# A change to a kernel

A Trainium2 kernel in raw Bass. Each change is traced through the code before it is run; then its result is given, and at the end why.

## The inputs

From the reference program:

~~~python
D_MODEL = 1024
BATCH = 1
SEQ = 1024
DEPTH = 1
N_MIXERS = 2
N_MEM = 256
MIX_WIDTH = 3 * D_MODEL // 4
MEM_HEADS = 4
MEM_HEAD_DIM = D_MODEL // 16
MEM_WIDTH = MEM_HEADS * MEM_HEAD_DIM
CHUNK = 64
GLA_HEADS = 4
GLA_KEY_WIDTH = D_MODEL // 2
GLA_DK = GLA_KEY_WIDTH // GLA_HEADS
GLA_DV = MIX_WIDTH // GLA_HEADS
GLA_GATE_RANK = 16
GLA_GATE_NORMALIZER = 16.0
GLA_IN_WIDTH = 2 * GLA_KEY_WIDTH + 2 * MIX_WIDTH + GLA_GATE_RANK + MEM_WIDTH
HG_EXPAND = 128
HG_HEADS = MIX_WIDTH // HG_EXPAND
HG_DK = HG_EXPAND
HG_DV = MIX_WIDTH // HG_HEADS
HG_IN_WIDTH = 4 * MIX_WIDTH + MEM_WIDTH
N_GROUPS = 4
EXPERTS_PER_GROUP = 4
N_EXPERTS = N_GROUPS * EXPERTS_PER_GROUP
EXPERT_FF = 256
TOP_K_IN_GROUP = 2
NORM_EPS = 1e-6
kernel_name = 'hybrid_gla_hgrn2_memxattn_hmoe'
_drawn_inputs = setup_inputs
def setup_inputs(seed: int = 0) -> dict:
    key = jax.random.key(seed)
    ks = jax.random.split(key, 24)
    n_gla = (DEPTH + N_MIXERS - 1) // N_MIXERS
    n_hg = DEPTH // N_MIXERS
    def nrm(k, shape, scale):
        return jax.random.normal(k, shape, jnp.float32) * scale
    def gain(k, shape):
        return 1.0 + 0.02 * jax.random.normal(k, shape, jnp.float32)
    return {
        'x': nrm(ks[0], (BATCH, SEQ, D_MODEL), 1.0),
        'mem': nrm(ks[1], (BATCH, N_MEM, D_MODEL), 1.0),
        'mix_norm': gain(ks[2], (DEPTH, D_MODEL)),
        'ffn_norm': gain(ks[3], (DEPTH, D_MODEL)),
        'mem_norm': gain(ks[4], (DEPTH, D_MODEL)),
        'final_norm': gain(ks[5], (D_MODEL,)),
        'gla_w_in': nrm(ks[6], (n_gla, D_MODEL, GLA_IN_WIDTH), D_MODEL ** -0.5),
        'gla_w_gate_up': nrm(ks[7], (n_gla, GLA_GATE_RANK, GLA_KEY_WIDTH), GLA_GATE_RANK ** -0.5),
        'gla_b_gate': nrm(ks[8], (n_gla, GLA_KEY_WIDTH), 0.1),
        'gla_out_norm': gain(ks[9], (n_gla, GLA_DV)),
        'hg_w_in': nrm(ks[10], (n_hg, D_MODEL, HG_IN_WIDTH), D_MODEL ** -0.5),
        'hg_lower_bounds': nrm(ks[11], (DEPTH, MIX_WIDTH), 0.1),
        'hg_out_norm': gain(ks[12], (n_hg, HG_DV)),
        'w_mem_kv': nrm(ks[13], (DEPTH, D_MODEL, 2 * MEM_WIDTH), D_MODEL ** -0.5),
        'w_out': nrm(ks[14], (DEPTH, MIX_WIDTH + MEM_WIDTH, D_MODEL), (MIX_WIDTH + MEM_WIDTH) ** -0.5),
        'w_group': nrm(ks[15], (DEPTH, D_MODEL, N_GROUPS), D_MODEL ** -0.5),
        'b_group': nrm(ks[16], (DEPTH, N_GROUPS), 0.01),
        'w_router': nrm(ks[17], (DEPTH, D_MODEL, N_EXPERTS), D_MODEL ** -0.5),
        'b_router': nrm(ks[18], (DEPTH, N_EXPERTS), 0.01),
        'w_up': nrm(ks[19], (DEPTH, N_EXPERTS, D_MODEL, 2 * EXPERT_FF), D_MODEL ** -0.5),
        'w_down': nrm(ks[20], (DEPTH, N_EXPERTS, EXPERT_FF, D_MODEL), EXPERT_FF ** -0.5),
    }
def setup_inputs(seed=0):
    import zlib
    import numpy as np
    out = dict(_drawn_inputs(seed))
    spreads = {}
    factors = {'mem_norm': 8.0,
     'final_norm': 7.313,
     'gla_out_norm': 16.558,
     'b_group': 36.59,
     'b_router': 51.831,
     'ffn_norm': 7.44,
     'gla_b_gate': 2.939}
    for name, (base, spread) in spreads.items():
        noise = np.random.default_rng([zlib.crc32(name.encode()), seed]).standard_normal(out[name].shape)
        drawn = base * np.exp(spread * noise) if base else spread * noise
        out[name] = __import__('jax').numpy.asarray(drawn.astype(out[name].dtype))
    for name, factor in factors.items():
        out[name] = (out[name] * factor).astype(out[name].dtype)
    return out
~~~

## The kernel

This version passes the check below. Parts that the changes do not touch are left out, as marked.

~~~python
from contextlib import ExitStack
import concourse.bass as bass
from concourse import mybir
P = 128
class Chain:
    def __init__(self, eng, sem):
        self.eng, self.sem, self.base, self.n, self.turn, self.per = eng, sem, 0, 0, 0, 0
    def link(self, ins):
        ins.then_inc(self.sem, 1)
        self.n += 1
        self.eng.wait_ge(self.sem, self.turn * self.per + (self.base + self.n))
    def enter(self, turn, per):
        self.turn, self.per = turn, per
    def leave(self, turns):
        assert self.n - self.start == self.per, (self.n - self.start, self.per)
# ... lines 16 to 19 left out
def hybrid_layer(nc, x, mem, mix_norm, ffn_norm, mem_norm, final_norm, gla_w_in, gla_w_gate_up,
# ... lines 21 to 25 left out
    ds = bass.ds
    T, D = x.shape[1], x.shape[2]
    N_MEM = mem.shape[1]
    TILES, KD = T // P, D // P
    HEADS = 4
    KEY = gla_w_gate_up.shape[2]
# ... lines 32 to 40 left out
    EXPERTS = w_router.shape[2]
    PER = EXPERTS // GROUPS
    FF = w_down.shape[2]
    KF = FF // P
# ... lines 45 to 50 left out
    PAIRS = ((T * CHOICES + EXPERTS * (P - 1)) // P + 1) // 2
    BLOCKS = 2 * PAIRS
    COLS = BLOCKS + 2
    assert DK == P and KD == 8 and T % 512 == 0 and D == 1024
# ... lines 55 to 59 left out
    h_dram = nc.dram_tensor("h_rows", [T, D], f32, kind="Internal").ap()
    u_dram = nc.dram_tensor("u_rows", [T, D], f32, kind="Internal").ap()
    y_dram = nc.dram_tensor("y_rows", [BLOCKS * P, D], f32, kind="Internal").ap()
    with ExitStack() as ctx:
# ... lines 64 to 69 left out
        def later(name, base, at, shape):
            return nc.alloc_sbuf_tensor_at(name, shape, f32r, offset=base + 4 * at)
        region_a_base = (nc.sbuf_base + 31) // 32 * 32
        region_a = sb("region_a", [P, KD * T])
        ring_base = (nc.sbuf_base + 31) // 32 * 32
        ring = sb("weight_ring", [P, 2, KD, 512])
# ... lines 76 to 79 left out
        work_base = (nc.sbuf_base + 31) // 32 * 32
# ... lines 81 to 91 left out
        w_route = sb("w_route", [P, KD, GROUPS + EXPERTS])
        b_route = sb("b_route", [P, GROUPS + EXPERTS])
        logits = sb("logits", [P, TILES, GROUPS + EXPERTS])
# ... lines 95 to 104 left out
        HK, UNIT = KD // 2, 256
        assert ring_base == region_a_base + 4 * KD * T
        xT = later("xT_parts", region_a_base, 0, [P, 2, KD, T])
        memT = later("memT_parts", acts_base, 20480, [P, 2, KD, N_MEM])
        pieces = later("weight_pieces", work_base, 0, [P, 2, 2, HK, UNIT])
# ... lines 110 to 123 left out
        uT = region_a[:, 2048:3072].rearrange("p (k t) -> p k t", k=KD)
        catT = region_a[:, 3072:4096].rearrange("p (k t) -> p k t", k=KD)
# ... lines 126 to 158 left out
        zeros_built, y_cleared = sem("zeros_built"), sem("y_cleared")
# ... lines 160 to 162 left out
        raw_loaded, part_high = sems("raw_loaded", 3), sems("part_high", 3)
        part_low_dve, part_low_pool, part_used = sems("part_low_dve", 3), sems("part_low_pool", 3), sems("part_used", 3)
# ... lines 165 to 174 left out
        UNITS = [("mem_k", w_kv, 0, MEMW), ("mem_v", w_kv, MEMW, MEMW), ("rank", w_in, 2 * KEY + 2 * MIX, P),
                 ("mem_q", w_in, 2 * KEY + 2 * MIX + RANK, MEMW), ("k", w_in, KEY, UNIT), ("k", w_in, KEY + UNIT, UNIT),
                 ("q", w_in, 0, UNIT), ("q", w_in, UNIT, UNIT)]
        FIRST_VG, ALL_UNITS = len(UNITS), len(UNITS) + 2 * MIX // UNIT
        FIRST_K = 4
        assert MEMW == N_MEM == UNIT and T == 1024 and HEADS == 4
        def kind_of(n):
            return UNITS[n][0] if isinstance(n, int) and n < FIRST_VG else "vg"
        def banks_of(n):
            return {"mem_k": (0, 1), "mem_v": (2, 3), "rank": (0, 1)}.get(kind_of(n), (0, 1, 2, 3))
        def fills(n, b):
            if isinstance(n, int):
# ... lines 187 to 190 left out
        def gate_at(n, kh):
            m = (n - FIRST_K) * 2 + kh if isinstance(n, int) else -1
# ... lines 193 to 200 left out
        def vg_columns(n):
            at = (n - FIRST_VG) * UNIT
            return slice(at, at + UNIT) if isinstance(n, int) else ds(at, UNIT)
        def unit_result(n, b):
            bank, kind = psum[4 + b], kind_of(n)
            g, half = b // 2, slice(b % 2 * 512, b % 2 * 512 + 512)
# ... lines 207 to 219 left out
        w_out_half = [ring[:, 0, :, :], ring[:, 1, :, :]]
        USES = [4, 4, 3, 3, 3, 3, 2, 3]
        rt = region_a
        def small(at, *dims):
            n = 1
            for d in dims:
                n *= d
            v = rt[:, at:at + n]
            if len(dims) == 2:
                return v.rearrange("p (a b) -> p a b", a=dims[0])
            if len(dims) == 3:
# ... lines 231 to 242 stand in the diff
        y_rows = [region_a[:, 6272:6272 + D], qk[:, :, :, :].rearrange("p a h t -> p (a h t)")]
        silu = [mix[:, :, :].rearrange("p h d -> p (h d)")[:, u * FF:(u + 1) * FF] for u in range(2)]
        hid = [gate[:, :, :].rearrange("p h d -> p (h d)")[:, u * FF:(u + 1) * FF] for u in range(2)]
        final_gain = region_a[:, 3200:4224]
        y_a, y_b, h_in, o_out = (acts[:, n * DEEP * D:(n + 1) * DEEP * D].rearrange("p (u n) -> p u n", u=DEEP) for n in range(4))
        f_stat = acts[:, 4 * DEEP * D:4 * DEEP * D + 3 * DEEP]
        f_sum, f_mean, f_inv = (f_stat[:, n * DEEP:(n + 1) * DEEP] for n in range(3))
        G, E, TG, TE = GROUPS, EXPERTS, TILES * GROUPS, TILES * EXPERTS
        g_max, e_top, e_second = small(0, TILES), small(8, TILES), small(16, TILES)
        g_prob, w_first, w_sec, seen = small(24, TILES), small(32, TILES), small(40, TILES), small(48, TILES)
        g_exp, g_hot = small(64, TILES, G), small(96, TILES, G)
# ... lines 254 to 283 left out
        def at_tile(t):
            return slice(t * P, t * P + P) if isinstance(t, int) else ds(t * P, P)
        def one_tile(t):
            return slice(t, t + 1) if isinstance(t, int) else ds(t, 1)
        def hold(eng, sem, value):
            if not (isinstance(value, int) and value <= 0):
                eng.wait_ge(sem, value)
        XT = TILES + MTILES
        assert TILES % 4 == 0 and MTILES == 2
# ... lines 293 to 302 left out
        def is_mem(g):
            return isinstance(g, int) and g == TILES // 4
# ... lines 305 to 315 left out
                    step(g, u)
        def is_zero(v):
            return isinstance(v, int) and v == 0
        def ahead(i, u):
            return (i + u, 1 - u)
        def behind(i, u):
            return (i - (1 - u), 1 - u)
        def number(i, u):
            return i * 2 + u
        FIXED = EXPERTS // 2
        def plan_of(eng, i, u):
# ... lines 327 to 332 stand in the diff
        def all_pairs(eng, step):
            for u in range(2):
                step(0, u)
            with eng.Fori(1, FIXED) as i:
                for u in range(2):
                    step(i, u)
            extra = eng.value_load(extra_pairs[0:1, E - 1:E], min_val=0, max_val=PAIRS - FIXED)
            with eng.Fori(0, PAIRS - FIXED) as g:
                with eng.If(extra > g):
                    for u in range(2):
                        step(g + FIXED, u)
# ... lines 344 to 346 left out
        def _(sp):
            def load_tile(g, u):
                n = g * 4 + u
                hold(sp, norm_ready, n - 3)
                src = mem[0, u * P:(u + 1) * P, :] if is_mem(g) else x[0, at_tile(n), :]
                sp.dma_start(x_in[:, u, :], src).then_inc(x_loaded[u], 16)
                if is_zero(g) and u == 0:
                    load_gains()
            def load_gains():
                sp.dma_start(mix_gain, mix_norm[0:1, :].partition_broadcast(P).rearrange("p a n -> p (a n)")).then_inc(gains_loaded, 16)
                sp.dma_start(mem_gain, mem_norm[0:1, :].partition_broadcast(P).rearrange("p a n -> p (a n)")).then_inc(gains_loaded, 16)
            def load_unit_piece(n, kh):
                rows_k = slice(kh * HK, (kh + 1) * HK)
                hold(sp, piece_low[kh], n)
                if kind_of(n) != "vg":
                    _, src, at, width = UNITS[n]
                    cols_n = slice(at, at + width)
                else:
                    src, width, at = w_in, UNIT, (n - FIRST_VG) * UNIT + 2 * KEY
                    cols_n = slice(at, at + UNIT) if isinstance(n, int) else ds(at, UNIT)
                sp.dma_start(raw_pieces[:, kh, :, 0:width], src[:, rows_k, cols_n]).then_inc(piece_loaded[kh], 16)
            norm_tiles(load_tile)(sp)
# ... lines 369 to 371 left out
            all_units(sp, load_unit)
            for b in range(4):
                sp.wait_ge(job_filled[b], fills(ALL_UNITS, b))
            sp.dma_start(ffn_gain, ffn_norm[0:1, :].partition_broadcast(P).rearrange("p a n -> p (a n)")).then_inc(ffn_gain_loaded, 16)
            for n in range(2):
                sp.dma_start(ring[:, n, :, :], w_o[:, :, n * 512:(n + 1) * 512]).then_inc(w_out_loaded, 16)
            sp.wait_ge(zeros_built, 1)
            CLEAR = (BLOCKS - EXPERTS) * P // TILES
            assert CLEAR % P == 0
            with sp.Fori(0, TILES) as t:
                rows_of_y = y_dram[ds(t * CLEAR + EXPERTS * P, CLEAR), :].rearrange("(p b) (a n) -> p (b a) n", p=P, n=256)
                sp.dma_start(rows_of_y, zeros.unsqueeze(1).to_broadcast([P, CLEAR // P * (D // 256), 256])).then_inc(y_cleared, 16)
                sp.wait_ge(h_stored, t * 16)
                sp.wait_ge(u_ready, t)
                sp.dma_start(h_tile, x[0, ds(t * P, P), :]).then_inc(x_tile_loaded, 16)
                sp.wait_ge(drained[3], t * 3 + 3)
                sp.dma_start(h_dram[ds(t * P, P), :], h_tile).then_inc(h_stored, 16)
                sp.wait_ge(u_ready, t + 1)
# ... lines 390 to 409 stand in the diff
                sp.wait_ge(y_stored[u], more * 16 + 16 * FIXED)
            sp.wait_ge(tables_ready, 1)
            sp.dma_start(final_gain, final_norm.rearrange("(a n) -> a n", a=1).partition_broadcast(P).rearrange("p a n -> p (a n)")).then_inc(final_gain_loaded, 16)
            def load_h(g, u):
                hold(sp, out_ready, g * DEEP - DEEP + u + 1 if not is_zero(g) else 0)
                t = g * DEEP + u
                sp.dma_start(h_in[:, u, :], h_dram[at_tile(t), :]).then_inc(h_loaded[u], 16)
            def store_out(g, u):
                t = g * DEEP + u
                sp.wait_ge(out_ready, t + 1)
                sp.dma_start(out[0, at_tile(t), :], o_out[:, u, :]).then_inc(out_stored[u], 16)
            for u in range(DEEP):
                load_h(0, u)
            with sp.Fori(1, TILES // DEEP) as g:
# ... lines 424 to 428 left out
            for u in range(DEEP):
                sp.wait_ge(out_stored[u], 16 * (TILES // DEEP))
        @block.gpsimd
        def _(pool):
# ... lines 433 to 453 left out
            def rms(dst, mean, src, width):
                c.link(pool.tensor_tensor(mean, src, eps[:, 0:width], ALU.add))
                return pool.tensor_tensor(dst, mean, minus_half[:, 0:width], ALU.pow)
# ... lines 457 to 476 left out
            def exponent(t, f):
                bt = bT[:, :, at_tile(t)]
                hold(pool, fac_used[f % 3], t * 3 + f // 3)
                if f == 0:
                    f0 = fac[:, 0, :].rearrange("p (h t) -> p h t", h=HEADS)
                    pool.tensor_tensor(f0, bt[:, :, P - 1:P].to_broadcast([P, HEADS, P]), bt, ALU.subtract).then_inc(arg_ready, 1)
# ... lines 483 to 487 left out
                pool.tensor_tensor(fh[:, :, :, 0, :], mid, bh[:, :, :, 0, :], ALU.subtract)
                pool.tensor_tensor(fh[:, :, :, 1, :], bh[:, :, :, 1, :], mid, ALU.subtract).then_inc(arg_ready, 1)
# ... lines 490 to 529 left out
            c.link(pool.iota(iota_i[:, 0:P], [[1, P]], base=0, channel_multiplier=0))
            c.link(pool.tensor_copy(row_iota, iota_i[:, 0:P]))
            c.link(pool.tensor_copy(block_iota, iota_i[:, 0:COLS]))
            c.link(pool.tensor_scalar(expert_base, iota_i[:, 0:E], float(P), None, ALU.mult))
            c.link(pool.iota(iota_i[:, 0:TILES], [[P, TILES]], base=0, channel_multiplier=1))
            pool.tensor_copy(token_id, iota_i[:, 0:TILES]).then_inc(ones_built, 1)
            pool.wait_ge(tables_ready, 1)
            def gather(i, u):
                j = number(i, u)
                pool.tensor_copy(idx_tile[:, u:u + 1], token_table[:, slice(j, j + 1) if isinstance(j, int) else ds(j, 1)]).then_inc(idx_ready, 1)
                wait_apart((idx_ready, j + 1))
                pool.indirect_dma_start(rows[u], None, u_dram, bass.IndirectOffsetOnAxis(idx_tile[:, u:u + 1], 0)).then_inc(gathered[u], 16)
# ... lines 542 to 548 stand in the diff
                pool.wait_ge(gathered[u], (i + 1) * 16)
                pool.wait_ge(rows_filled[1], number(i, u) + 1)
                gather(i + 1, u)
                with pool.If(next_first > 0):
                    for p in range(2):
                        split_low(e + 1, p)
                if is_zero(number(i, u)):
                    split_low(0, 2)
                else:
                    with pool.If(first > 0):
                        split_low(e, 2)
            for u in range(2):
                gather(0, u)
            for p in range(2):
                split_low(0, p)
# ... lines 564 to 567 left out
            def gather_y(g, u):
                t = g * DEEP + u
                if not is_zero(g):
# ... lines 571 to 592 left out
        def _(act):
            def square_tile(g, u):
                act.wait_ge(x_loaded[u], g * 16 + 16)
                act.activation(junk[:, u, :], x_in[:, u, :], ACT.Square, scale=D ** -0.5, accum_out=sumsq[:, u:u + 1]).then_inc(sumsq_ready, 1)
            def evac_high(g, u):
                n = g * 4 + u
                for b in range(2):
                    act.wait_ge(x_transposed, n * 2 + (b + 1))
                    act.activation(transposed_tile(g, u)[:, 0, 4 * b:4 * b + 4, :], cols(2 * (u % 2) + b, 512, 4), ACT.Copy).then_inc(xT_high, 1)
            def tile_act(g, u):
                square_tile(g, u)
                if not (is_zero(g) and u == 0):
# ... lines 605 to 609 left out
            def split_high(n, kh):
                act.wait_ge(piece_loaded[kh], n * 16 + 16)
                if kh == 0:
                    hold(act, first_piece_used, n)
                elif not is_zero(n):
                    b = banks_of(n - 1)[-1]
                    act.wait_ge(job_filled[b], fills(n, b))
                w = width_of(n)
                act.activation(pieces[:, kh, 0, :, 0:w], raw_pieces[:, kh, :, 0:w], ACT.Copy).then_inc(piece_high[kh], 1)
# ... lines 619 to 628 left out
            def unit_act(n):
                for kh in range(2):
                    if not (isinstance(n, int) and n == ALL_UNITS - 1 and kh == 1):
                        split_high(*next_piece(n, kh))
                    if gate_at(n, kh) is not None:
                        gate_log_term(gate_at(n, kh))
                for b in banks_of(n):
                    if b % 2 == 0:
                        act.wait_ge(job_filled[b], fills(n, b) + 1)
                        dst, src, scale = unit_result(n, b)
                        act.activation(dst, src, ACT.Copy, scale=scale).then_inc(job_drained[b], 1)
                if isinstance(n, int) and n == FIRST_VG - 1:
# ... lines 641 to 643 left out
            split_high(0, 0)
# ... lines 645 to 657 left out
            def mix_act(t, s, ahead=True):
# ... lines 659 to 664 left out
                if t is not None:
# ... lines 666 to 668 left out
                    act.activation(k_decayedT[:, :, :], heads_of(6), ACT.Copy).then_inc(drained[6], 1)
# ... lines 670 to 681 left out
                if s is not None:
                    act.wait_ge(filled[7], s * 3 + 1)
                    hold(act, filled[3], s * 3)
                    act.activation(catT[:, 0:4, :], heads_of(7), ACT.Copy).then_inc(drained[7], 1)
                if t is not None:
# ... lines 687 to 693 left out
                    act.activation(probsT[:, 2:4, :, :].rearrange("p h m t -> p (h m) t"), heads_of(5), ACT.Copy).then_inc(drained[5], 1)
# ... lines 695 to 697 left out
                if s is not None:
# ... lines 699 to 701 left out
                    act.activation(u_tile, h_tile, ACT.Square, scale=D ** -0.5, accum_out=h_sumsq).then_inc(h_sumsq_ready, 1)
                    act.wait_ge(filled[7], s * 3 + 2)
                    act.activation(uT[:, 0:4, :], heads_of(7), ACT.Copy).then_inc(drained[7], 1)
                if t is not None and ahead:
                    factor(t + 1, 3)
            for f in (0, 2, 3):
                factor(0, f)
            mix_act(0, None)
            with act.Fori(1, TILES - 1) as t:
                mix_act(t, t - 1)
            mix_act(TILES - 1, TILES - 2, ahead=False)
            mix_act(None, TILES - 1)
            act.wait_ge(exp_arg, 1)
            act.activation(g_exp, g_exp, ACT.Exp).then_inc(exp_done, 1)
            act.wait_ge(exp_arg, 2)
            act.activation(w_sec, w_sec, ACT.Exp).then_inc(exp_done, 1)
# ... lines 718 to 724 stand in the diff
                    act.activation(rowsT[u][:, 0, 4 * b:4 * b + 4, :], heads_of(b), ACT.Copy).then_inc(rowsT_high[b], 1)
            def store_y(i, u):
                j = number(i, u)
                act.wait_ge(y_left, j + 1)
                act.wait_ge(y_right, j + 1)
                act.dma_start(y_dram[ds(j * P, P) if not isinstance(j, int) else slice(j * P, (j + 1) * P), :], y_rows[u]).then_inc(y_stored[u], 16)
            def hidT_split_high(i, u):
                act.wait_ge(hidT_filled, number(i, u) + 1)
                act.activation(hidT[:, u, 0, :, :], cols(3, KF * P, KF), ACT.Copy).then_inc(hidT_high, 1)
            def y_left_half(i, u):
                act.wait_ge(part_used[2], number(i, u) + 1)
                hold(act, y_stored[u], i * 16)
                act.activation(y_rows[u][:, 0:512], psum[4][:, :], ACT.Copy).then_inc(y_left, 1)
            def step_act(i, u):
                before, first, next_first = plan_of(act, i, u)
                e = before + first
                j = number(i, u)
# ... lines 742 to 751 stand in the diff
                if is_zero(number(i, u)):
                    split_high(0, 2, 0)
                else:
                    with act.If(first > 0):
                        split_high(e, 2, j - 1)
                if not is_zero(i):
                    store_y(i - 1, u)
            for p in range(2):
                split_high(0, p, 0)
            act.wait_ge(tables_ready, 1)
            rows_high(0, 0)
# ... lines 763 to 769 left out
            def square_sum(g, u):
                act.wait_ge(sum_ready, g * (2 * DEEP) + (2 * u + 2))
                if not is_zero(g):
                    act.wait_ge(out_stored[u], g * 16)
                act.activation(o_out[:, u, :], h_in[:, u, :], ACT.Square, scale=D ** -0.5, accum_out=f_sum[:, u:u + 1]).then_inc(f_sumsq, 1)
            final_tiles(act, square_sum)
        @block.vector
        def _(dve):
# ... lines 778 to 790 left out
            def evac_low(g, u):
                n = g * 4 + u
                dst = transposed_tile(g, u)
                for b in range(2):
                    dve.wait_ge(xT_high, n * 2 + (b + 1))
                    part = slice(4 * b, 4 * b + 4)
                    ins = dve.tensor_tensor(dst[:, 1, part, :], cols(2 * (u % 2) + b, 512, 4), dst[:, 0, part, :].bitcast(f32), ALU.subtract)
                ins.then_inc(xT_low, 1)
            def tile_dve(g, u):
                norm_tile(g, u)
                if not (is_zero(g) and u == 0):
# ... lines 802 to 812 left out
            def piece_split_low(n, kh):
                dve.wait_ge(piece_high[kh], n + 1)
                w = UNITS[n][3] if kind_of(n) != "vg" else UNIT
                dve.tensor_tensor(pieces[:, kh, 1, :, 0:w], raw_pieces[:, kh, :, 0:w], pieces[:, kh, 0, :, 0:w].bitcast(f32), ALU.subtract).then_inc(piece_low[kh], 1)
            def gate_sum(m):
# ... lines 818 to 824 left out
                for q in range(4):
                    part = slice(q * P, (q + 1) * P)
                    ins = dve.tensor_tensor_scan(bT[:, h, s * 512 + q * P:s * 512 + (q + 1) * P], min_term[u][:, part],
                                                 log_term[u][:, part], 0.0, ALU.add, ALU.subtract)
                ins.then_inc(gate_summed[u], 1)
            def unit_dve(n):
                for kh in range(2):
                    if not (isinstance(n, int) and n == ALL_UNITS - 1 and kh == 1):
# ... lines 833 to 835 left out
                for b in banks_of(n):
                    if b % 2 == 1:
                        dve.wait_ge(job_filled[b], fills(n, b) + 1)
                        dst, src, scale = unit_result(n, b)
                        dve.tensor_scalar(dst, src, scale, None, ALU.mult).then_inc(job_drained[b], 1)
# ... lines 841 to 848 left out
            def heads_done(t):
                return 0 if isinstance(t, int) and t == 0 else (t - 1) * 3 + 1
            def level(t, lvl):
                f, s = lvl + 2, (P // 2) >> lvl
                dve.wait_ge(exp_ready, t * 9 + (f + 1 if f > 3 else f))
                hold(dve, filled[lvl % 2], t * 4 + lvl // 2)
                fh = fac[:, f % 3, :].rearrange("p (h b a s) -> p h b a s", h=HEADS, a=2, s=s)
                oh = qk[:, lvl % 2, :, :].rearrange("p h (b a s) -> p h b a s", a=2, s=s)
                kh = kT[:, :, at_tile(t)].rearrange("p h (b a s) -> p h b a s", a=2, s=s)
                qh = qT[:, :, at_tile(t)].rearrange("p h (b a s) -> p h b a s", a=2, s=s)
                dve.tensor_tensor(oh[:, :, :, 0, :], kh[:, :, :, 0, :], fh[:, :, :, 0, :], ALU.mult)
                dve.tensor_tensor(oh[:, :, :, 1, :], qh[:, :, :, 1, :], fh[:, :, :, 1, :], ALU.mult).then_inc(fac_used[f % 3], 1)
            def keep(t, lvl):
                before = (filled[2], heads_done(t)) if lvl == 0 else (drained[(lvl - 1) % 2], t * 4 + ((lvl - 1) // 2 + 1))
                wait_apart((filled[lvl % 2], t * 4 + (lvl // 2 + 1)), before)
                mask = masks[:, lvl:lvl + 1, :].to_broadcast([P, HEADS, P])
                dve.copy_predicated(scoresT[:, :, :], mask, heads_of(lvl % 2)).then_inc(drained[lvl % 2], 1)
            fac_heads = [fac[:, f, :].rearrange("p (h t) -> p h t", h=HEADS) for f in range(2)]
            def start_tile(t):
                dve.wait_ge(exp_ready, t * 9 + 1)
                hold(dve, filled[6], t * 2)
                dve.tensor_tensor(k_decayed[:, :, :], kT[:, :, at_tile(t)], fac_heads[0], ALU.mult).then_inc(fac_used[0], 1)
# ... lines 871 to 877 stand in the diff
                if s is not None:
                    for b in (4, 5):
                        dve.wait_ge(filled[b], s * 3 + 3)
                    for b in (2, 3):
                        dve.wait_ge(filled[b], s * 3 + 1)
                    dve.wait_ge(decay_ready, s + 1)
                    for h in range(HEADS):
                        ins = dve.scalar_tensor_tensor(state[:, h, :], state[:, h, :], decay_all[:, h:h + 1],
                                                       cols(4 + h // 2, 2 * DV, 2)[:, h % 2, :], ALU.mult, ALU.add)
                        if h % 2:
                            ins.then_inc(drained[4 + h // 2], 1)
                    dve.wait_ge(o_sq_ready, s + 1)
# ... lines 890 to 895 stand in the diff
                if s is not None:
                    dve.wait_ge(o_rstd_ready, s + 1)
                    hold(dve, filled[3], s * 3)
                    for b in (3, 2):
                        dve.tensor_tensor(mix[:, 2 * (b - 2):2 * (b - 1), :], cols(b, 2 * DV, 2),
                                          o_rstd[:, 2 * (b - 2):2 * (b - 1)].unsqueeze(2).to_broadcast([P, 2, DV]), ALU.mult).then_inc(drained[b], 1)
                if t is not None:
                    hold(dve, drained[5], t * 3)
                    for b in (4, 5):
                        dve.wait_ge(filled[b], t * 3 + 1)
                        c.link(dve.tensor_reduce(neg_max[:, 2 * (b - 4):2 * (b - 3)], cols(b, 512, 2), AX.X, ALU.max, negate=True))
                    dve.tensor_scalar(neg_max, neg_max, M_SCALE, None, ALU.mult).then_inc(negmax_ready, 1)
                    keep(t, 0)
                    level(t, 2)
# ... lines 910 to 912 left out
                if t is not None:
                    keep(t, 1)
                    level(t, 3)
                    keep(t, 2)
                    level(t, 4)
# ... lines 918 to 922 left out
                    level(t, 5)
                    keep(t, 4)
                    level(t, 6)
# ... lines 926 to 933 left out
                if s is not None:
                    dve.wait_ge(x_tile_loaded, s * 16 + 16)
                    for b in (2, 3):
                        dve.wait_ge(filled[b], s * 3 + b)
                        half = slice((b - 2) * 512, (b - 1) * 512)
# ... lines 939 to 979 left out
            dve.tensor_tensor(g_exp, gl, g_max.unsqueeze(2).to_broadcast(wide), ALU.subtract).then_inc(exp_arg, 1)
# ... lines 981 to 988 left out
            dve.tensor_tensor(w_sec, e_second, e_top, ALU.subtract).then_inc(exp_arg, 1)
# ... lines 990 to 1012 left out
            c.link(dve.tensor_tensor(code_high, extra_upto, extra, ALU.subtract))
# ... lines 1014 to 1032 left out
            now, after, before = expert_f[:, 1:COLS], expert_f[:, 2:COLS + 1], expert_f[:, 0:COLS - 1]
            c.link(dve.tensor_tensor(plan_f, after, now, ALU.not_equal))
            c.link(dve.scalar_tensor_tensor(plan_f, before, 2.0, plan_f, ALU.mult, ALU.add))
            c.link(dve.tensor_tensor(plan_first, now, before, ALU.not_equal))
# ... lines 1037 to 1039 left out
            c.link(dve.tensor_copy(extra_pairs, code_low))
            c.link(dve.tensor_scalar(extra_pairs, extra_pairs, 1, None, ALU.logical_shift_right))
            for n in range(2 * TILES):
                u = n % 2
                if n >= 2:
                    dve.wait_ge(hot_used, n - 1)
                choice, t = n // TILES, n % TILES
                c.link(dve.tensor_scalar(row_hot[u], row_iota, row_f[:, choice, t:t + 1], None, ALU.is_equal))
                dve.tensor_scalar(block_hot[u], block_iota, block_f[:, choice, t:t + 1], token_id[:, t:t + 1],
                                  ALU.is_equal, ALU.mult).then_inc(hot_ready, 1)
            dve.wait_ge(table_filled, 1)
            dve.tensor_copy(token_table, psum[2][:, 0:COLS]).then_inc(tables_ready, 1)
# ... lines 1052 to 1058 stand in the diff
                    ins = dve.tensor_tensor(rowsT[u][:, 1, 4 * b:4 * b + 4, :], heads_of(b), rowsT[u][:, 0, 4 * b:4 * b + 4, :].bitcast(f32), ALU.subtract)
                ins.then_inc(rowsT_low, 1)
            def hidT_split_low(i, u):
                dve.wait_ge(hidT_high, number(i, u) + 1)
                dve.tensor_tensor(hidT[:, u, 1, :, :], cols(3, KF * P, KF), hidT[:, u, 0, :, :].bitcast(f32), ALU.subtract).then_inc(hidT_low, 1)
            def y_right_half(i, u):
                dve.wait_ge(part_used[2], number(i, u) + 1)
                hold(dve, y_stored[u], i * 16)
                dve.tensor_copy(y_rows[u][:, 512:1024], psum[5][:, :]).then_inc(y_right, 1)
            def step_dve(i, u):
                before, first, next_first = plan_of(dve, i, u)
                e = before + first
# ... lines 1071 to 1080 stand in the diff
                if is_zero(number(i, u)):
                    split_low(0, 2)
                else:
                    with dve.If(first > 0):
                        split_low(e, 2)
            dve.wait_ge(tables_ready, 1)
            for p in range(2):
                split_low(0, p)
            rows_low(0, 0)
            more = all_pairs(dve, step_dve)
            last = more + (FIXED - 1)
# ... lines 1092 to 1108 left out
            def final_step(g, u):
# ... lines 1110 to 1112 left out
                elif not is_zero(g):
# ... lines 1114 to 1117 left out
        def _(pe):
            pe.wait_ge(ident_built, 1)
            def turn(dst, src, inc=None):
                ins = pe.transpose(dst, src, ident[:, :])
                if inc is not None:
                    ins.then_inc(inc, 1)
            def transpose_tile(g, u):
# ... lines 1125 to 1127 left out
                for k in range(KD):
# ... lines 1129 to 1140 left out
            def products(n, kh, b):
                bank, kind = psum[4 + b], kind_of(n)
                g, half = b // 2, slice(b % 2 * 512, b % 2 * 512 + 512)
# ... lines 1144 to 1147 left out
                if kind == "mem_k":
                    return [(bank[:, 0:N_MEM], w(slice(b * P, (b + 1) * P)), x(slice(0, N_MEM), memT))]
                if kind == "mem_v":
                    return [(bank[:, 0:MEMW], x(slice((b - 2) * P, (b - 1) * P), memT), w(slice(0, MEMW)))]
                if kind == "rank":
                    return [(bank[:, :], w(slice(0, P)), x(half))]
                if kind != "vg":
                    return [(bank[:, :], w(slice(g * P, (g + 1) * P)), x(half))]
                return [(cols(4 + b, 512, 2)[:, e, :], x(slice((2 * b + e) * P, (2 * b + e + 1) * P)), w(slice(0, UNIT))) for e in range(2)]
# ... lines 1157 to 1183 left out
            def out_projection(s):
# ... lines 1185 to 1188 left out
                for b in (2, 3):
                    for k in range(KD):
                        ins = pe.matmul(psum[b][:, :], catT[:, k, :], w_out_half[b - 2][:, k, :], start=(k == 0), stop=(k == KD - 1))
                        if k == KD - 1:
                            ins.then_inc(filled[b], 1)
                        yield
            def mix_pe(t, s):
                mix_flat = mix[:, :, :].rearrange("p h d -> p (h d)")
                if t is not None:
# ... lines 1198 to 1203 left out
                    for b in (4, 5):
                        use(b, t, 0)
                        part = slice((b - 4) * MHD, (b - 3) * MHD)
# ... lines 1207 to 1270 left out
                if s is not None:
                    pe.wait_ge(drained[7], s * 3 + 2)
                    pe.wait_ge(drained[2], s * 3 + 3)
                    for k in range(KD):
                        ins = pe.matmul(psum[7][:, 0:G + E], uT[:, k, :], w_route[:, k, :], start=(k == 0), stop=(k == KD - 1))
# ... lines 1276 to 1299 left out
            for n in range(2 * TILES):
                pe.wait_ge(hot_ready, n + 1)
                ins = pe.matmul(psum[2][:, 0:COLS], row_hot[n % 2], block_hot[n % 2], start=(n == 0), stop=(n == 2 * TILES - 1))
                ins.then_inc(hot_used if n < 2 * TILES - 1 else table_filled, 1)
            pe.wait_ge(tables_ready, 1)
            def rows_transposed(i, u):
                pe.wait_ge(gathered[u], i * 16 + 16)
                hold(pe, rowsT_low, number(i, u))
                for b in range(2):
                    for k in range(4 * b, 4 * b + 4):
                        turn(heads_of(b)[:, k - 4 * b, :], rows[u][:, k * P:(k + 1) * P], rows_filled[b] if k == 4 * b + 3 else None)
# ... lines 1311 to 1317 stand in the diff
                    weights_split(e, p)
                    for k in range(KD // 2):
                        for a, b in PASSES:
                            ins = pe.matmul(psum[2 + 4 * u][:, :], rowsT[u][:, a, p * KD // 2 + k, :],
# ... lines 1322 to 1327 stand in the diff
                for k in range(KF):
                    turn(psum[3][:, k * P:(k + 1) * P], hid[u][:, k * P:(k + 1) * P], hidT_filled if k == KF - 1 else None)
            def down_product(i, u, e):
                pe.wait_ge(hidT_low, number(i, u) + 1)
                hold(pe, y_left, number(i, u))
                hold(pe, y_right, number(i, u))
                weights_split(e, 2)
                for n in range(2):
                    for k in range(KF):
                        for a, b in PASSES:
                            ins = pe.matmul(psum[4 + n][:, :], hidT[:, u, a, k, :], slot_of(2, b, slice(k * D + n * 512, k * D + n * 512 + 512), e),
                                            start=(k == 0 and a + b == 0), stop=(k == KF - 1 and a == 1))
# ... lines 1340 to 1348 stand in the diff
            rows_transposed(0, 0)
            more = all_pairs(pe, step_pe)
            last = more + (FIXED - 1)
            hid_transposed(last, 1)
            down_product(last, 1, EXPERTS - 1)
INS = ["x", "mem", "mix_norm", "ffn_norm", "mem_norm", "final_norm", "gla_w_in", "gla_w_gate_up",
       "gla_b_gate", "gla_out_norm", "w_mem_kv", "w_out", "w_group", "b_group", "w_router", "b_router",
       "w_up", "w_down"]
def kernel(**inputs):
    import numpy as np
    import concourse.bacc as bacc
# ... lines 1360 to 1372 left out
~~~

## The check

Each version is built for the chip and then run in the instruction-level simulator with its race detector on. The run must end, and the outputs must be finite and agree with the reference within bounds. A version can fail by a data race, a semaphore race, a deadlock, NaN or inf, wrong values, a read of memory that it has not written, or a refusal by the build. The simulator fills memory that was never written with NaN and refuses most reads of bytes that still belong to an earlier tile.

## Change 1, to the kernel above

~~~diff
--- before.py
+++ after.py
@@ -231,12 +231,12 @@
                 return v.rearrange("p (a b c) -> p a b c", a=dims[0], b=dims[1])
             return v
         PIECE = KD // 2 * 2 * FF
-        assert PIECE == KF * D and 3 * PIECE <= 6144
+        assert PIECE == KF * D and 4 * PIECE == 2 * KD * 512
         POOL_SHARE = 512
         ring_flat = ring[:, :, :, :].rearrange("p u k n -> p (u k n)")
-        raw = [ring_flat[:, p * PIECE:(p + 1) * PIECE] for p in range(3)]
+        raw = ring_flat.rearrange("p (r n) -> p r n", r=4)
         parts = later("weight_parts", acts_base, 0, [P, 2, 3, 2, PIECE])
-        rowsT = [later("rowsT_parts0", ring_base, 3 * PIECE, [P, 2, KD, P]),
+        rowsT = [later("rowsT_parts0", work_base, 2560, [P, 2, KD, P]),
                  later("rowsT_parts1", region_a_base, 4224, [P, 2, KD, P])]
         hidT = later("hidT_parts", mqT_base, 0, [P, 2, 2, KF, P])
         rows = [fac[:, 0:2, :].rearrange("p a n -> p (a n)"), mqT[:, 1, :]]
@@ -327,6 +327,9 @@
             j = number(i, u)
             v = eng.value_load(plan[0:1, slice(j, j + 1) if isinstance(j, int) else ds(j, 1)], min_val=0, max_val=4 * EXPERTS - 1)
             return v >> 2, v & 1, (v >> 1) & 1
+        def raw_of(p, share, e):
+            r = (e * 3 + p) & 3
+            return raw[:, slice(r, r + 1) if isinstance(e, int) else ds(r, 1), share].rearrange("p a n -> p (a n)")
         def slot_of(p, part, share, e):
             slot = slice(e % 2, e % 2 + 1) if isinstance(e, int) else ds(e & 1, 1)
             return parts[:, slot, p, part, share].rearrange("p a n -> p (a n)")
@@ -390,20 +393,21 @@
                 sp.dma_start(u_dram[ds(t * P, P), :], u_tile).then_inc(u_stored, 16)
             def load_piece(e, p):
                 one = slice(e, e + 1) if isinstance(e, int) else ds(e, 1)
-                hold(sp, part_low_dve[p], e)
-                hold(sp, part_low_pool[p], e)
+                before, at_least = ((2, e - 1), (0, e), (1, e))[p]
+                sp.wait_ge(y_cleared, 16 * TILES)
+                hold(sp, part_low_dve[before], at_least)
+                hold(sp, part_low_pool[before], at_least)
                 src = up_rows[one, :, p * KD // 2:(p + 1) * KD // 2, :] if p < 2 else down_rows[one, :, :, :]
                 width = src.shape[-1]
-                sp.dma_start(raw[p].rearrange("p (k n) -> p k n", n=width), src.rearrange("e p k n -> p (e k) n")).then_inc(raw_loaded[p], 16)
+                sp.dma_start(raw_of(p, slice(0, PIECE), e).rearrange("p (k n) -> p k n", n=width), src.rearrange("e p k n -> p (e k) n")).then_inc(raw_loaded[p], 16)
             sp.wait_ge(y_cleared, 16 * TILES)
             sp.wait_ge(filled[3], TILES * USES[3])
-            for e, p in ((0, 0), (0, 1), (0, 2), (1, 0), (1, 1)):
-                load_piece(e, p)
+            for e in range(2):
+                for p in range(3):
+                    load_piece(e, p)
             with sp.Fori(2, EXPERTS) as e:
-                for p in range(2):
+                for p in range(3):
                     load_piece(e, p)
-                load_piece(e - 1, 2)
-            load_piece(EXPERTS - 1, 2)
             sp.wait_ge(tables_ready, 1)
             more = sp.value_load(extra_pairs[0:1, E - 1:E], min_val=0, max_val=PAIRS - FIXED)
             for u in range(2):
@@ -542,7 +546,7 @@
             def split_low(e, p):
                 share = slice(PIECE - POOL_SHARE, PIECE)
                 pool.wait_ge(part_high[p], e + 1)
-                pool.tensor_tensor(slot_of(p, 1, share, e), raw[p][:, share], slot_of(p, 0, share, e).bitcast(f32), ALU.subtract).then_inc(part_low_pool[p], 1)
+                pool.tensor_tensor(slot_of(p, 1, share, e), raw_of(p, share, e), slot_of(p, 0, share, e).bitcast(f32), ALU.subtract).then_inc(part_low_pool[p], 1)
             def step_pool(i, u):
                 before, first, next_first = plan_of(pool, i, u)
                 e = before + first
@@ -718,7 +722,7 @@
             def split_high(e, p, used):
                 act.wait_ge(raw_loaded[p], e * 16 + 16)
                 hold(act, part_used[p], used)
-                act.activation(slot_of(p, 0, slice(0, PIECE), e), raw[p], ACT.Copy).then_inc(part_high[p], 1)
+                act.activation(slot_of(p, 0, slice(0, PIECE), e), raw_of(p, slice(0, PIECE), e), ACT.Copy).then_inc(part_high[p], 1)
             def rows_high(i, u):
                 for b in range(2):
                     act.wait_ge(rows_filled[b], number(i, u) + 1)
@@ -742,10 +746,11 @@
                 if not is_zero(i):
                     y_left_half(i - 1, u)
                 with act.If(next_first > 0):
-                    for p in range(2):
-                        split_high(e + 1, p, j)
+                    split_high(e + 1, 0, j)
                 if not is_zero(j):
                     hidT_split_high(*behind(i, u))
+                with act.If(next_first > 0):
+                    split_high(e + 1, 1, j)
                 rows_high(*ahead(i, u))
                 act.wait_ge(part_used[1], j + 1)
                 act.activation(silu[u], psum[2 + 4 * u][:, 0:FF], ACT.Silu).then_inc(silu_ready, 1)
@@ -871,7 +876,6 @@
                 hold(dve, filled[5], t * 3 - 1)
                 dve.tensor_scalar(mq_tile[:, :, :], mqT[:, :, at_tile(t)], 1.0, None, ALU.mult).then_inc(mq_ready, 1)
                 level(t, 0)
-                level(t, 1)
             def mix_dve(t, s, ahead=True):
                 if t is not None:
                     kt, qt = kT[:, :, at_tile(t)], qT[:, :, at_tile(t)]
@@ -890,6 +894,7 @@
                     hold(dve, o_rstd_ready, s)
                     dve.tensor_reduce(o_sumsq, o_sq[:, :, :], AX.X, ALU.add).then_inc(o_sumsq_ready, 1)
                 if t is not None:
+                    level(t, 1)
                     dve.wait_ge(exp_ready, t * 9 + 4)
                     hold(dve, filled[2], heads_done(t))
                     dve.tensor_tensor(q_decayed[:, :, :], qt, fac_heads[1], ALU.mult).then_inc(fac_used[1], 1)
@@ -1052,7 +1057,7 @@
             def split_low(e, p):
                 share = slice(0, PIECE - POOL_SHARE)
                 dve.wait_ge(part_high[p], e + 1)
-                dve.tensor_tensor(slot_of(p, 1, share, e), raw[p][:, share], slot_of(p, 0, share, e).bitcast(f32), ALU.subtract).then_inc(part_low_dve[p], 1)
+                dve.tensor_tensor(slot_of(p, 1, share, e), raw_of(p, share, e), slot_of(p, 0, share, e).bitcast(f32), ALU.subtract).then_inc(part_low_dve[p], 1)
             def rows_low(i, u):
                 for b in range(2):
                     dve.wait_ge(rowsT_high[b], number(i, u) + 1)
@@ -1071,10 +1076,11 @@
                 if not is_zero(i):
                     y_right_half(i - 1, u)
                 with dve.If(next_first > 0):
-                    for p in range(2):
-                        split_low(e + 1, p)
+                    split_low(e + 1, 0)
                 if not is_zero(number(i, u)):
                     hidT_split_low(*behind(i, u))
+                with dve.If(next_first > 0):
+                    split_low(e + 1, 1)
                 rows_low(*ahead(i, u))
                 dve.wait_ge(silu_ready, number(i, u) + 1)
                 dve.tensor_tensor(hid[u], psum[2 + 4 * u][:, FF:2 * FF], silu[u], ALU.mult).then_inc(hid_ready, 1)
@@ -1311,7 +1317,7 @@
             def weights_split(e, p):
                 pe.wait_ge(part_low_dve[p], e + 1)
                 pe.wait_ge(part_low_pool[p], e + 1)
-            def up_product(i, u, e):
+            def up_product(i, u, e, between):
                 pe.wait_ge(rowsT_low, number(i, u) + 1)
                 hold(pe, hid_ready, number(i, u) - 1)
                 for p in range(2):
@@ -1322,6 +1328,8 @@
                                             slot_of(p, b, slice(k * 2 * FF, (k + 1) * 2 * FF), e),
                                             start=(p == 0 and k == 0 and a + b == 0), stop=(p == 1 and k == KD // 2 - 1 and a == 1))
                     ins.then_inc(part_used[p], 1)
+                    if p == 0:
+                        between()
             def hid_transposed(i, u):
                 pe.wait_ge(hid_ready, number(i, u) + 1)
                 hold(pe, hidT_low, number(i, u))
@@ -1340,9 +1348,10 @@
                 ins.then_inc(part_used[2], 1)
             def step_pe(i, u):
                 before, first, _ = plan_of(pe, i, u)
-                up_product(i, u, 0 if is_zero(number(i, u)) else before + first)
-                if not is_zero(number(i, u)):
-                    hid_transposed(*behind(i, u))
+                if is_zero(number(i, u)):
+                    up_product(i, u, 0, lambda: None)
+                else:
+                    up_product(i, u, before + first, lambda: hid_transposed(*behind(i, u)))
                 rows_transposed(*ahead(i, u))
                 if not is_zero(number(i, u)):
                     down_product(*behind(i, u), before)
~~~

### Trace

1. The hunks in order.
- Constants: the assert becomes `4 * PIECE == 2 * KD * 512`. `raw` becomes a four-slot view of the ring. `rowsT[0]` moves from the ring tail to `work_base` offset 2560.
- `raw_of(p, share, e)` is new, with slot `(e * 3 + p) & 3`.
- sp `load_piece`: new reuse waits, a repeated `y_cleared` wait, a new destination, and load order (e,0),(e,1),(e,2). Semaphores: `raw_loaded`, `part_low_dve`, `part_low_pool`.
- pool `split_low`, act `split_high`, dve `split_low`: `raw[p]` becomes `raw_of`.
- act `step_act` and dve `step_dve`: the split of piece 1 moves after the hidT split.
- dve: `level(t, 1)` moves from `start_tile` into `mix_dve`.
- pe: `up_product` gains `between`, so `hid_transposed` runs between its two halves; psum 2 or 6, and 3.

2. Sizes. `PIECE = KD // 2 * 2 * FF` is 4*2*256 = 2048 and KF*D is 2*1024 = 2048. The ring holds 2*8*512 = 8192 = 4*2048, so the assert holds. `raw_of` masks with 3, so r stays in 0..3, and merging a size-one axis is the form `slot_of` already uses. Operand dtypes and memories are those of the old lines.

3. Does any slot get overwritten before its reader is done? Number the pieces m = 3e+p; slot m&3 was last held by m-4.
- p=0: 3e-4 is (e-2, 2), whose split makes the count e-1. The code has `(2, e - 1)`.
- p=1: 3e-3 is (e-1, 0), count e. The code has `(0, e)`.
- p=2: 3e-2 is (e-1, 1), count e. The code has `(1, e)`.
Trips: e=0 skips all three. e=1 has (2,0) skipped, (0,1), (1,1). e=2 has (2,1), (0,2), (1,2). e=15 has (2,14), (0,15), (1,15). Both low splits wait for `part_high`, so act's read is also over. The data slots are guarded by the two `hold` lines.

4. Could the loads starve? (e,0) needs piece 2 of e-2, split at that expert's first block. (e,1) needs (e-1,0) and (e,2) needs (e-1,1), both split before expert e-1 starts. Each lies before the demand for the new load, so the sp order closes without a cycle.

5. Is `raw_loaded[p]` still unambiguous with four slots and three semaphores? The consumer is `act.wait_ge(raw_loaded[p], e * 16 + 16)`. Formerly (e,p) held on `part_low_dve[p]` and `part_low_pool[p]` reaching e, so piece (e-1,p) had landed and been read before another DMA could raise `raw_loaded[p]`.
- Now sp issues (0,0) into slot 0, (0,1) into 1, (0,2) into 2, (1,0) into 3. For (1,0) the pair is (2, 0), and `hold` drops a value of 0. The only remaining wait is on `y_cleared`, met beforehand and unrelated to (0,0).
- So (0,0) and (1,0) can be in flight together, each adding 16 to `raw_loaded[0]`. Act's first `split_high(0, 0, 0)` waits for 16. Some of those counts can come from (1,0) while (0,0) still has engines unfinished. The wait can then pass early, and act copies slot 0 before it has fully landed.

6. Does one sp queue order these two? The Trainium skill's DMA page says that completion is not FIFO per issuing engine. It also says that two DMAs in flight sharing one semaphore let a wait for 16·(k+1) pass before DMA k has landed, and it prescribes one semaphore per in-flight slot. Even when both use the same 16 engines, one engine can finish its share of (1,0) while another still works on (0,0). Nothing printed orders them.

7. Is this only at the start? For (2,0) the hold is part_low[2] >= 1, piece (0,2). Earlier sp waits give part_low[0] >= 1 and part_low[1] >= 1. None requires (1,0) to have landed if expert 0 has more than one block, so counts 17 to 48 of `raw_loaded[0]` can then mix likewise. For p=1, (e,1) waits on the split of (e-1,0), not on (e-1,1), so `raw_loaded[1]` has the same fault. For p=2, (e,2) waits on (e-1,1), not on (e-1,2). All three semaphores are affected.

8. `rowsT[0]` at its new place spans 2*8*128 = 2048 words, 2560 to 4608 from `work_base`. `fac` (3*512) plus `qk` (2*4*128) make 2560, which would fit a start just after them, but the allocation lines 81 to 91 are left out. Its first write, `rows_high(0, 0)`, follows `act.wait_ge(tables_ready, 1)`, after mixing and routing. Whether a buffer still alive shares those words cannot be read here.

9. The pe reorder: does `between` form a cycle? Take step j.
- pe: first half of block j; `hid_transposed(j-1)`, waiting hid_ready >= j and hidT_low >= j-1; second half, waiting for part_low[1] of e; `rows_transposed(j+1)`; `down_product(j-1)`.
- hid_ready j is made by dve in step j-1, whose silu needs part_used[1] >= j from pe step j-1.
- When block j begins expert e, part_low[1] of e comes from act, dve and pool in step j-1, after hidT split j-2, which needs only `hid_transposed(j-2)` in pe step j-1. That precedes its second half, which uses an older piece.
- Act step j: piece 0 waits part_used[0] >= j; hidT split waits hidT_filled >= j, made after pe's first half; piece 1 waits part_used[1] >= j. All are earlier or available.
No cycle appears. The transposes write psum 3 while the open sum is in bank 2 or 6, so no `has_written` bits of that sum are cleared.

10. Part slots. `split_high(e + 1, p, j)` still waits for part_used[p] >= j, which covers blocks through j-1, hence every use of expert e-1 in the same parity slot. Pool's waits on `part_high` 0 then 1 match act's order; act's piece 1 does not wait for pool.

11. `level(t, 1)` keeps its place between f=0 and f=6 on `fac_used[0]`, and still precedes `q_decayed`. It now sits behind waits such as `o_sq_ready`. Pool's and pe's sequences for these are left out, so a cycle there can be neither shown nor excluded.

12. Ranking. Steps 5 to 7 give a fault visible in printed lines and independent of routing data: act's first wait on `raw_loaded[0]` can be met by increments of two unordered DMAs. It is present from the first expert. The early read of slot 0 is its consequence, so the semaphore finding should come first. Steps 8 and 11 remain merely unknown. The forecast is a semaphore race on `raw_loaded`; the residual chance of passing rests on the check treating same-queue DMAs as ordered.

Verdict before the run: it fails with a semaphore race (chance of passing: 17 in 100).

### Result

The version failed with a semaphore race.

~~~text
SemaphoreRace: Activation (I-2169) waits for semaphore $192 raw_loaded0 >= 16, which can be met by SP (I-189) (incremented it to 16) and also by SP (I-195) (incremented it to 32): on hardware the wait may pass after either.
~~~

## Trying a fix

Step 5 found this: SP's I-189 and I-195 are pieces (0,0) and (1,0), and Activation's I-2169 wait for raw_loaded0 >= 16 accepts either. Per-slot semaphores would need run-time selection; a landing wait in `load_piece` instead covers all three counters named in step 7.

~~~diff
--- before.py
+++ after.py
@@ -398,4 +398,5 @@
                 hold(sp, part_low_dve[before], at_least)
                 hold(sp, part_low_pool[before], at_least)
+                hold(sp, raw_loaded[p], e * 16)
                 src = up_rows[one, :, p * KD // 2:(p + 1) * KD // 2, :] if p < 2 else down_rows[one, :, :, :]
                 width = src.shape[-1]
~~~

Piece (e,p) is issued only after (e-1,p) brought `raw_loaded[p]` to 16e, so its increments follow those that Activation counted. Slot reuse and the four-slot ring stay. The added wait needs only a DMA already issued, so it closes no cycle. Remaining risks are the unseen words under `rowsT[0]` and the moved `level(t, 1)`, which the first fault may have hidden. Chance of passing: 77 in 100.

The patched version passed the check.

The run confirms that the landing wait removes the race on all three counters and that no further fault appears in the simulator; the patched version was not run on a chip. It cures the fault: the DMAs that share a semaphore are now ordered. Given up is the overlap of (e,p) with (e-1,p); loads of different pieces may still be in flight together. The move of `rowsT[0]` passed only together with the rest.

## Why change 1 failed

The deciding rule is in the Trainium skill's DMA page: DMAs from one issuer do not complete in FIFO order, and two in flight on one semaphore can let a wait for 16·(k+1) pass before DMA k has landed. Before the change `hold(sp, part_low_dve[p], e)` and its pool twin made each load wait until the previous one of its piece was split. After it, nothing makes (1,0) wait for (0,0), so a chip could copy slot 0 before (0,0) has fully landed; this was not run on a chip.

The trace in hindsight. Step 5 decided it, with step 6 supplying the rule. The message settles only `raw_loaded[0]`; step 7's mixing on the other two semaphores and at later experts follows from the code but was not reported. Steps 8 and 11 rested on left-out lines. The patched version keeps the new place of `rowsT[0]`, the `level(t, 1)` move and the `between` order, so its pass answers steps 8, 9 and 11 for the simulator only.

To carry over. When a ring gains slots so that loads run further ahead, check for each wait on a completion semaphore that every DMA which it does not count is ordered after that wait or after the completion of the DMAs that it counts: a wait guarding slot reuse need not also order the DMAs that share a semaphore.
